# A change to a kernel

A Trainium2 kernel in raw Bass. Each change is traced through the code before it is run; then its result is given, and at the end why.

## The inputs

From the reference program:

~~~python
D_MODEL = 1024
BATCH = 1
SEQ = 256
DEPTH = 1
DEC_BATCH = 8
DEC_SEQ = 4
PAST_LEN = 2048
PAGE_SIZE = 128
ML_H = 4
ML_DK = 128
ML_DV = 128
ML_W = ML_H * ML_DV
MLSTM_CHUNK = 64
GD_H = 4
GD_DK = 128
GD_DV = 128
GD_W = GD_H * GD_DV
GD_CONV_CH = 2 * GD_H * GD_DK + GD_W
CONV_W = 4
GDN_CHUNK = 64
XA_H = 4
XA_DH = 128
XA_W = XA_H * XA_DH
MEM_LEN = 256
N_GROUPS = 4
EXPERTS_PER_GROUP = 4
N_EXPERTS = N_GROUPS * EXPERTS_PER_GROUP
TOP_K_IN_GROUP = 2
D_EXPERT = 512
EPS = 1e-6
IN_SIZES = (ML_H * ML_DK, ML_H * ML_DK, ML_W, ML_H, ML_H, ML_W,
            GD_CONV_CH, GD_H, GD_H, GD_W,
            XA_W,
            D_MODEL, D_MODEL, D_MODEL)
N_IN = sum(IN_SIZES)
kernel_name = 'hybrid_mlstm_gdn_memxattn_hmoe_step'
~~~

The reference program's inputs, by name, type and shape:

~~~text
x_prompt: float32 [1, 256, 1024]
x_sample: float32 [8, 4, 1024]
mem_prompt: float32 [1, 256, 1024]
cache_mem_k: float32 [1, 8, 256, 4, 128]
cache_mem_v: float32 [1, 8, 256, 4, 128]
state_mlstm_C: float32 [1, 8, 4, 128, 128]
state_mlstm_n: float32 [1, 8, 4, 128]
state_mlstm_m: float32 [1, 8, 4]
state_gdn_S: float32 [1, 8, 4, 128, 128]
state_gdn_conv: float32 [1, 8, 3, 1536]
norm_mix: float32 [1, 1024]
w_in: float32 [1, 1024, 7696]
b_igate: float32 [1, 4]
b_fgate: float32 [1, 4]
mlstm_norm: float32 [1, 512]
conv_w: float32 [1, 4, 1536]
a_log: float32 [1, 4]
dt_bias: float32 [1, 4]
gdn_norm: float32 [1, 128]
mem_norm: float32 [1, 1024]
w_mem_kv: float32 [1, 1024, 1024]
w_br_mlstm: float32 [1, 512, 1024]
w_br_gdn: float32 [1, 512, 1024]
w_br_xattn: float32 [1, 512, 1024]
w_out: float32 [1, 1024, 1024]
norm_ffn: float32 [1, 1024]
w_router_group: float32 [1, 1024, 4]
b_router_group: float32 [1, 4]
w_router_expert: float32 [1, 1024, 16]
b_router_expert: float32 [1, 16]
w_exp_gate: float32 [1, 16, 1024, 512]
w_exp_up: float32 [1, 16, 1024, 512]
w_exp_down: float32 [1, 16, 512, 1024]
final_norm: float32 [1024]
~~~

## The kernel

This version passes the check below. Parts that the changes do not touch are left out, as marked.

~~~python
from contextlib import ExitStack
import numpy as np
import concourse.bass as bass
from concourse import mybir
F32 = mybir.dt.float32
I32 = mybir.dt.int32
ALU = mybir.AluOpType
ACT = mybir.ActivationFunctionType
AX = mybir.AxisListType
D = 1024
KD = D // 128
SEQ, NB, DS = 256, 8, 4
NS = NB * DS
T = SEQ + NS
TILES = [(0, 128), (128, 128), (SEQ, NS)]
# ... lines 16 to 25 left out
G, EG = 4, 4
E = G * EG
SLOTS = 64
EPS = 1e-6
NEG = -1e30
RING, UNIT = 6, 4096
# ... lines 32 to 34 left out
ARENA, SMALL = 19056, 1620
# ... lines 36 to 46 left out
C_ID, C_NEGP, C_NEGS, C_LVL = 0, 128, 256, 288
# ... lines 48 to 52 left out
C_FIRST = C_TRI + 128
C_N = C_FIRST + 3 * EG
C_RST = C_N
C_Z = C_RST + T
C_ALL = C_Z + D
NONE = 4096.0
PASS_STEPS, POOL_TICKS = 15, 16
def constants():
# ... lines 61 to 77 left out
    t[:, C_FIRST:C_FIRST + 3 * EG] = np.arange(3 * EG) % EG != 0
# ... lines 79 to 81 left out
def build(nc, a, out):
# ... lines 83 to 108 left out
    def place(start, *shape):
        n = int(np.prod(shape[1:]))
        assert start + n <= ARENA, (start, shape)
        v = arena[0:shape[0], start:start + n]
        if len(shape) == 3:
            v = v.rearrange("p (a b) -> p a b", b=shape[2])
        if len(shape) == 4:
            v = v.rearrange("p (a b c) -> p a b c", b=shape[2], c=shape[3])
        return v, start + n
# ... lines 118 to 141 left out
    ring_full = [sem(f"ring_full{s}") for s in range(RING + 2)]
# ... lines 143 to 161 left out
    def sg(name):
        if name not in S:
            S[name] = sem(name)
        return S[name]
# ... lines 166 to 182 left out
    xin, p = place(5828, 128, 5, D)
    memT, p = place(p, 128, KD, MEM)
    junk, p = place(p, 128, D)
# ... lines 186 to 268 left out
    kds = cst[:, C_SEL:C_SEL + DH]
    vn_stack = cst[:, C_LVL:C_LVL + DH]
    vns = cst[0:NS, C_LVL + 256:C_LVL + 256 + W]
    Ss[0], q = spare(S0_, 128, NB, DH)
    Ss[1], q = spare(q, 128, NB, DH)
    Ss[2], q = spare(0, 128, NB, DH)
    Ss[3], q = spare(q, 128, NB, DH)
    x2, p = place(ARENA - 3 * D, 128, 3, D)
    sid = ctx.enter_context(nc.sbuf_tensor("sid", [128, 6], mybir.dt.uint32))
    xrows = nc.dram_tensor("moe_in", (E * SLOTS, D), F32, kind="Internal").ap()
    zrows = nc.dram_tensor("moe_out", ((E - EG) * SLOTS, D), F32, kind="Internal").ap()
    hT_flat = hT[:, :, :].rearrange("p a b -> p (a b)")
    PAIR_STEP = B1
    h2p, p = place(B0, 128, 3, D)
    assert p <= PAIR_STEP
    x2T = hT[:, :, :]
    hg, p = place(M0, 128, KD, 4 * SLOTS)
    assert PAIR_STEP + UNIT <= M0 and p <= ARENA - 3 * D
# ... lines 287 to 292 stand in the diff
              place(PAIR_STEP + UNIT, NS, EG * SLOTS)[0]]
    assert B0 + 3 * D + EG * SLOTS <= PAIR_STEP and PAIR_STEP + UNIT + EG * SLOTS <= M0
    yrows = ring[:, 2:4, :].rearrange("p a b -> p (a b)")[:, 0:3 * D].rearrange("p (t n) -> p t n", t=3)
    scaled = [xg[0][:, 0:512], xg[0][:, 512:1024], xg[1][:, 0:512]]
    gfin = cst[:, C_LVL + 512:C_LVL + 512 + D]
    assert C_LVL + 512 + D <= C_BCOL
    outp = [hT_flat[:, D:2 * D], brT[2][:, :, :].rearrange("p a b -> p (a b)")[:, 0:D]]
    actb = brT[0][:, :, :].rearrange("p a b -> p (a b)")[:, 512:1024].rearrange("p (a b) -> p a b", a=2)
    actT = [brT[0][:, :, :].rearrange("p a b -> p (a b)")[:, 256 * j:256 * j + 256] for j in range(2)]
    actT += [cst[:, C_LVL + 256 * j:C_LVL + 256 * j + 256] for j in range(2)]
    OUT_ORDER = ((0, 0), (0, 1), (2, 0), (2, 1), (1, 0), (1, 1))
    LAST_ORDER = (2, 0, 1)
    route = brT[1][:, :, :].rearrange("p a b -> p (a b)")
    sel = route[:, 0:6 * E].rearrange("p (t k e) -> p t k e", t=3, k=2)
    prod = route[:, 6 * E:12 * E].rearrange("p (t k e) -> p t k e", t=3, k=2)
    slot0, rank2, past, sidf, w_in_pass, w_low = (route[:, 12 * E + 8 * j:12 * E + 8 * j + 6] for j in range(6))
    ea = route[:, 256:768].rearrange("p (a b) -> p a b", a=2)
    FIRST_PAIRS = 2
    pick = [route[:, 768:768 + 6 * SLOTS].rearrange("p (t n) -> p t n", t=3),
            place(UNIT + D, 128, 3, 2 * SLOTS)[0]][0:FIRST_PAIRS]
# ... lines 313 to 322 left out
    not_in = tiny(128, 3, EG)[:, :, 0:2 * FIRST_PAIRS]
    first_rank = tiny(128, 3, EG)[:, :, 0:2 * FIRST_PAIRS]
# ... lines 325 to 354 left out
    for kind, j, n in (("br", 0, 0), ("gate", 0, 0), ("gate", 0, 1), ("gate", 2, 0), ("br", 2, 0), ("gate", 2, 1),
# ... lines 356 to 359 left out
        else:
            units.append((("gate", j, n), cols_of(w_in, O_GATE + j * D + n * 512)))
# ... lines 362 to 369 left out
    def unit_ready(name):
        n = unit_no[name]
        return ring_full[UNIT_SLOT[n]], 16 * UNIT_SLOT[0:n + 1].count(UNIT_SLOT[n])
# ... lines 373 to 375 left out
    GROUP += [("aT", e, 2) for e in range(4)] + [("dn", j, 3 + j % 2) for j in range(4)]
# ... lines 377 to 391 left out
    PAIR_SLOTS = [6, 2, 4, 0]
    NPAIR = len(PAIR_SLOTS)
    slot_before = [max((n for n in range(NU) if UNIT_SLOT[n] == s_), default=-1) for s_ in range(8)]
    def pair_no(kind, e, g):
        return 6 * g + G_PAIRS[g].index(("gu", e) if kind in "gu" else ("d", e // 2))
    def gslot(kind, e, g):
        return PAIR_SLOTS[pair_no(kind, e, g) % NPAIR] + ((kind == "u") if kind in "gu" else e % 2)
    def gunits(s_):
        if s_ < RING:
            return ring[:, s_:s_ + 2, :]
# ... lines 402 to 404 left out
    def gunit(kind, e, g):
        s_ = gslot(kind, e, g)
        return ring[:, s_, :] if s_ < RING else arena[:, (s_ - RING) * PAIR_STEP:(s_ - RING) * PAIR_STEP + UNIT]
    def pair_rows(rows, pr_, g):
        r = SLOTS * (EG * g + 2 * pr_)
# ... lines 410 to 412 left out
    def gready(kind, e, p, g):
        s_ = gslot(kind, e, g)
        before = UNIT_SLOT.count(s_)
        return ring_full[s_], p * (16 * 6 * G // NPAIR) + 16 * (before + pair_no(kind, e, g) // NPAIR + 1)
# ... lines 417 to 428 left out
    def lmoved(kind, j, p):
        b, n = l_order(kind, j, p)
        return free[b], n + 1
    def tokens_use(pr_, nn, t):
        return ("ys", pr_) if t == 2 else (("y", pr_, nn), t)
# ... lines 434 to 439 left out
    def gfilled(kind, j, p, g):
        b, n = g_order(kind, j, p, g)
        return full[b], n + 1
    def gtaken(kind, j, p, g):
        b, n = g_order(kind, j, p, g)
        return free[b], n
    def moved(kind, j, p, g):
        b, n = g_order(kind, j, p, g)
        return free[b], n + 1
    def gbank(kind, j):
        return PS[:, g_uses[(kind, j)][0], :]
    def gfull(kind, j):
        return full[g_uses[(kind, j)][0]]
    def gfree(kind, j):
        return free[g_uses[(kind, j)][0]]
    FILL = [[[0], [1], [2], [3], [4]], [[5], [6], [7], [], [8]]]
    GATES = [(j, c) for j in (0, 2) for c in range(KD)] + [(1, c) for c in range(6)]
    BRANCHES = [(j, c) for j in (0, 2) for c in range(KD)]
    PART_AT = [{"caches": "GGG", "raw": "G", "turned": "GG", "forms": "B", "KK": "GGGG", "X0": "B", "X1": "G", "Y1": "G", "X2": "G", "Y2": "G", "X3": "B",
                "Y3": "G", "X4": "G", "Y4": "G", "X5": "G", "Y5": "B", "wT": "GG", "vn0": "GGB", "vn1": "GGGGB",
                "hb": "GGGGGGGG"},
               {"raw": "B", "forms": "GG", "KK": "GG", "X0": "B", "X1": "G", "Y1": "G", "X2": "G", "Y2": "G", "X3": "B",
                "Y3": "G", "X4": "G", "Y4": "G", "X5": "G", "Y5": "B", "wT": "GG", "vn0": "BGG", "vn1": "BGGGGB",
# ... lines 463 to 469 stand in the diff
        g, b = done["G"], done["B"]
        while g < 4 * len(GATES) or b < len(BRANCHES):
            for part in "GGGGB":
                if part == "G" and g < 4 * len(GATES):
                    order.append(part)
                    g += 1
                if part == "B" and b < min(len(BRANCHES), g // 4):
                    order.append(part)
                    b += 1
        return order
    block = ctx.enter_context(nc.Block())
    @block.tensor
    def _(pe):
        def use(name, b):
            uses[name] = (b, count[b])
            if count[b]:
                pe.wait_ge(free[b], count[b])
            count[b] += 1
# ... lines 488 to 833 left out
        def branch(j, c, b=7):
# ... lines 835 to 837 left out
            for k in range(H):
                ins = pe.matmul(o[:, 0:T], unit(("br", j))[:, D * k + 128 * c:D * k + 128 * c + 128], brT[j][:, k, :],
# ... lines 840 to 1010 left out
        for which in rest_of(parts_done):
# ... lines 1012 to 1032 left out
        def turn_x2(t, hf):
# ... lines 1034 to 1036 left out
            for c in range(4):
                ins = pe.transpose(o[:, c * n:(c + 1) * n], x2[0:n, t, 512 * hf + 128 * c:512 * hf + 128 * c + 128],
# ... lines 1039 to 1102 left out
        def turn_slots(pr_, p, g):
            picked = g == 0 and isinstance(p, int)
            if not picked:
                pe.wait_ge(*((sg(f"xg{pr_}"), 16 * (3 * p + g)) if g else (sg(f"xf{pr_}"), 16 * p)))
            for hf in range(2):
                if picked:
                    pe.wait_ge(*taken(("pick", pr_, hf)))
                pe.wait_ge(*gtaken("xT", 2 * pr_ + hf, p, g))
                o = gbank("xT", 2 * pr_ + hf)
                for c in range(4):
                    ins = pe.transpose(o[:, 128 * c:128 * c + 128],
                                       xg[pr_][:, 512 * hf + 128 * c:512 * hf + 128 * c + 128], ident)
                ins.then_inc(gfull("xT", 2 * pr_ + hf), 1)
        def last_group(p):
            g = G - 1
            gate_up(0, p, g)
            turn_weights(p)
            gate_up(1, p, g)
            turn_act(0, p, g)
            turn_act(1, p, g)
            if BUSY:
                stay_busy(BUSY, p)
            down(0, p, g)
# ... lines 1126 to 1134 stand in the diff
            to_samples(1, p)
            to_tokens(1, 1, p)
        def group(p, g):
            if g == G - 1:
                last_group(p)
                return
            if g == 0 and isinstance(p, int):
                pick_rows(0)
            if g == 0:
                turn_slots(0, p, 0)
            for e in range(EG):
                gate_up(e, p, g)
                if e == 0 and g == 0 and isinstance(p, int):
                    pick_rows(1)
                if e == 1 and g == 0:
                    turn_slots(1, p, 0)
                if e == 1 and g < G - 1:
                    turn_slots(0, p, g + 1)
                if e == 2:
                    turn_act(0, p, g)
                    turn_act(1, p, g)
                if e == 3 and g < G - 1:
                    turn_slots(1, p, g + 1)
            turn_act(2, p, g)
            down(0, p, g)
            turn_act(3, p, g)
# ... lines 1161 to 1169 left out
        def to_tokens(pr_, nn, p):
            pe.wait_ge(*lmoved("pT", pr_, p))
            pe.wait_ge(*moved("dn", 2 * pr_ + nn, p, G - 1))
            for t in range(2):
                t0, n = TILES[t]
                pe.wait_ge(*ltaken(("y", pr_, nn), t, p))
                pe.matmul(lbank(("y", pr_, nn), t)[0:n, :], turned_w[pr_][:, t0:t0 + n],
                          outp[pr_][:, 512 * nn:512 * nn + 512], start=True, stop=True) \
                    .then_inc(lfull(("y", pr_, nn), t), 1)
        def to_samples(pr_, p):
            pe.wait_ge(*lmoved("pT", pr_, p))
            for nn in range(2):
                pe.wait_ge(*moved("dn", 2 * pr_ + nn, p, G - 1))
            pe.wait_ge(*ltaken("ys", pr_, p))
            for c in range(4):
                ins = pe.matmul(lbank("ys", pr_)[NS * c:NS * c + NS, 0:256], turned_w[pr_][:, SEQ:T],
                                outp[pr_][:, 256 * c:256 * c + 256], start=True, stop=True)
            ins.then_inc(lfull("ys", pr_), 1)
        def stay_busy(n, p):
            pe.wait_ge(*gtaken("dn", 0, p, G - 1))
# ... lines 1190 to 1203 stand in the diff
                                    start=(k == 0), stop=(k == KD - 1))
                if (g, e, k) == (0, 0, KD // 2 - 1) and isinstance(p, int):
                    ins.then_inc(sg("half_read"), 1)
            ins.then_inc(gfull("gu", e), 1)
        def turn_act(e, p, g):
            pe.wait_ge(sg("act"), (4 * p + g) * 4 + (e + 1))
            pe.wait_ge(*gtaken("aT", e, p, g))
            o = gbank("aT", e)
            for c in range(2):
                ins = pe.transpose(o[:, 128 * c:128 * c + 128],
                                   actb[:, e % 2, :].rearrange("p (n c) -> p c n", c=2)[:, c, :], ident)
            ins.then_inc(gfull("aT", e), 1)
        def last_down(p):
            g = G - 1
            pe.wait_ge(sg("d_half"), 32 * (p + 1))
            for nn in range(2):
                pe.wait_ge(*gtaken("dn", 2 + nn, p, g))
            for hf in range(2):
                if hf:
                    for x in range(2):
                        pe.wait_ge(*gready("d", 2 + x, p, g))
                for nn in range(2):
                    for cc in range(2):
                        c = 2 * hf + cc
                        for x in range(2):
                            w = gunit("d", 2 + x, g)[:, D * c + 512 * nn:D * c + 512 * nn + 512]
                            ins = pe.matmul(gbank("dn", 2 + nn)[64 * x:64 * x + 64, :],
                                            actT[2 + x][:, 128 * cc + 64 * hf:128 * cc + 64 * hf + 64], w,
                                            start=(c == 0), stop=(c == 3), skip_group_check=True)
                    if hf:
                        ins.then_inc(gfull("dn", 2 + nn), 1)
        def down(pr_, p, g):
# ... lines 1236 to 1240 left out
            for nn in range(2):
                for x in range(2):
                    pe.wait_ge(*gready("d", 2 * pr_ + x, p, g))
                if (g, pr_) == (0, 0) and isinstance(p, int):
                    pe.wait_ge(sg("d_first"), 32)
                pe.wait_ge(*gtaken("dn", 2 * pr_ + nn, p, g))
                o = gbank("dn", 2 * pr_ + nn)
                for c in range(4):
                    hf, cc = c // 2, c % 2
                    for x in range(2):
                        w = gunit("d", 2 * pr_ + x, g)[:, D * c + 512 * nn:D * c + 512 * nn + 512]
# ... lines 1252 to 1254 left out
                ins.then_inc(gfull("dn", 2 * pr_ + nn), 1)
# ... lines 1256 to 1264 left out
    def _(sp):
        def load_unit(n, name, src):
            sp.dma_start(unit(name).rearrange("p (c n) -> p c n", c=src.shape[1]), src) \
                .then_inc(ring_full[UNIT_SLOT[n]], 16)
        sp.dma_start(ident, a["table"][:, C_ID:C_ID + 128]).then_inc(sg("id_in"), 16)
        for j in (3, 4):
            sp.dma_start(xin[:, j, :], a["mem_prompt"][0, 128 * (j - 3):128 * (j - 2), :]).then_inc(sg(f"xin{j}"), 16)
        for k in range(0, KD, 2):
            sp.dma_start(unit("kvK")[:, 512 * k:512 * k + 1024].rearrange("p (c n) -> p c n", c=2),
                         units[0][1][:, k:k + 2, :]).then_inc(ring_full[0] if k == 6 else sg(f"kvK{k // 2}"), 16)
        for j, (t0, n) in enumerate(TILES):
            x = a["x_prompt"][0, t0:t0 + n, :] if j < 2 else a["x_sample"].rearrange("b s d -> (b s) d")
            sp.dma_start(xin[0:n, j, :], x).then_inc(sg(f"xin{j}"), 16)
        load_unit(1, *units[1])
        sp.dma_start(cst[:, C_NEGP:C_N], a["table"][:, C_NEGP:C_N]).then_inc(sg("cst_in"), 16)
        sp.dma_start(wg[:, :, 0:8], w_in[:, O_IF:O_IF + 8].rearrange("(c p) n -> p c n", p=128)) \
            .then_inc(sg("wg_in"), 16)
        sp.dma_start(wg[:, :, 8:16], w_in[:, O_GAB:O_GAB + 8].rearrange("(c p) n -> p c n", p=128)) \
            .then_inc(sg("wg_in"), 16)
        zrow = a["table"][:, C_Z:C_Z + D].unsqueeze(1)
        def last_reader(q, p):
# ... lines 1286 to 1291 stand in the diff
            kind, e = G_PAIRS[g][j]
            s_ = PAIR_SLOTS[q % NPAIR]
            if first and q == NPAIR:
                sp.wait_ge(sg("half_read"), 1)
                for ex in range(2):
                    sp.dma_start(gunit("d", ex, 0)[:, 0:2 * D], down_rows(a["w_exp_down"][0, ex], 0)) \
                        .then_inc(sg("d_first"), 16)
                sp.wait_ge(*last_reader(0, p))
                for ex in range(2):
                    sp.dma_start(gunit("d", ex, 0)[:, 2 * D:4 * D], down_rows(a["w_exp_down"][0, ex], 1)) \
                        .then_inc(ring_full[gslot("d", ex, 0)], 16)
# ... lines 1303 to 1309 stand in the diff
            elif s_ == 4:
                sp.wait_ge(sg("Ss_out"), 16 * H)
            elif s_ == 6:
                sp.wait_ge(*filled(("hbT", 2)))
                sp.wait_ge(sg("kv_out"), 32)
            else:
                for x in (s_, s_ + 1):
                    sp.wait_ge(*filled(unit_last[units[slot_before[x]][0]]))
            for kd_, ex in ((("g", e), ("u", e)) if kind == "gu" else (("d", 2 * e), ("d", 2 * e + 1))):
                if first and (q, kd_) == (0, "u"):
                    sp.wait_ge(sg("mixed"), KD)
                w = a[{"g": "w_exp_gate", "u": "w_exp_up", "d": "w_exp_down"}[kd_]][0, EG * g + ex]
                dst = gunit(kd_, ex, g)
                if q == 6 * G - 1:
                    sp.dma_start(dst[:, 0:2 * D], down_rows(w, 0)).then_inc(sg("d_half"), 16)
                elif kd_ == "d":
# ... lines 1326 to 1331 stand in the diff
            if q == NPAIR - 1:
# ... lines 1333 to 1338 stand in the diff
                        .then_inc(ring_full[gslot("d", ex, g)], 16)
        def load_pairs(p):
            for q in range(6 * G):
                load_pair(q, p)
        for n, (name, src) in enumerate(units[2:], 2):
            if unit_before(n) is not None:
                sp.wait_ge(*filled(unit_last[units[unit_before(n)][0]]))
            if name == ("gate", 2, 0):
                sp.wait_ge(*filled("hcsT"))
            load_unit(n, name, src)
            if unit_no["gout"] <= n < unit_no["gout"] + 2:
                r = 512 * (n - unit_no["gout"])
                sp.dma_start(xrows[r:r + 512, :].rearrange("(p c) n -> p c n", p=128), bc(zrow, 128, 4, D)) \
                    .then_inc(sg("zeroed"), 16)
        load_pairs(0)
        sp.wait_ge(sg("flag"), 1)
        most = sp.value_load(flag[0:1, 0:1], min_val=0, max_val=T)
        with sp.If(most > SLOTS):
# ... lines 1357 to 1370 left out
    def _(pool):
        small_in = sg("small_in")
        for dst, src in ((bias4[:, 0:1], a["b_igate"][0]), (bias4[:, 1:2], a["b_fgate"][0]),
                         (bias4[:, 2:3], a["dt_bias"][0]), (bias4[:, 3:4], a["a_log"][0])):
            pool.dma_start(dst, src.rearrange("(n a) -> n a", a=1)).then_inc(small_in, 16)
# ... lines 1376 to 1413 left out
        def value_rows(b):
            dst, done = (Vb[b], sg(f"Vb{b}")) if b < 4 else (Kb[b - 4], sg(f"Kb{b - 4}"))
            pool.dma_start(dst, a["cache_mem_v"][0, b].rearrange("(c p) h d -> p c (h d)", p=128)).then_inc(done, 16)
# ... lines 1417 to 1454 left out
        for t, (t0, n) in enumerate(TILES):
            x = a["x_prompt"][0, t0:t0 + n, :] if t < 2 else a["x_sample"].rearrange("b s d -> (b s) d")
            pool.dma_start(x2[0:n, t, :], x).then_inc(sg("x2_in"), 16)
        for h in range(H):
            pool.wait_ge(sg("Ssd"), h + 1)
            pool.dma_start(out["S_s"][0, :, h].rearrange("b k v -> k b v"), Ss[h]).then_inc(sg("Ss_out"), 16)
        pool.dma_start(gfin, a["final_norm"].partition_broadcast(128)).then_inc(sg("gfin_in"), 16)
        ticks = [0]
        def waited(p):
            if not isinstance(p, int):
                pool.wait_ge(sg("tick"), POOL_TICKS * (p - 1) + (ticks[0] + 1))
                pool.tensor_tensor(tick, ident[0:1, 0:1], ident[0:1, 0:1], ALU.mult).then_inc(sg("tick"), 1)
                ticks[0] += 1
        def scatter_rows():
            for t, (t0, n) in enumerate(TILES):
                for k in range(2):
                    pool.indirect_dma_start(xrows, bass.IndirectOffsetOnAxis(sid[0:n, 2 * t + k:2 * t + k + 1], 0),
                                            h2p[0:n, t, :], None, bounds_check=E * SLOTS - 1, oob_is_err=False) \
                        .then_inc(sg("x_out"), 16)
        def gather_rows(p):
            for pr_ in range(2):
# ... lines 1476 to 1489 stand in the diff
        def slots_group(p, g):
            if g == 0:
                pool.wait_ge(sg("x_out"), 96 * (p + 1))
                for pr_ in range(2):
                    pool.wait_ge(*gfilled("xT", 2 * pr_ + 1, p, 0))
                    read_slots(pr_, p, 1)
            for pr_ in range(2):
                if g + 2 < G:
                    pool.wait_ge(*gfilled("xT", 2 * pr_ + 1, p, g + 1))
                    read_slots(pr_, p, g + 2)
            if g == G - 1:
# ... lines 1501 to 1506 stand in the diff
                    pool.wait_ge(*moved("dn", 2 * pr_ + nn, p, g))
                waited(p)
                pool.dma_start(pair_rows(zrows, pr_, g), outp[pr_]).then_inc(sg(f"z_out{pr_}"), 16)
        pool.memset(tick, 0.0).then_inc(sg("tick"), 1)
        pool.wait_ge(sg("zeroed"), 32)
        pool.wait_ge(sg("h2p"), 3)
        pool.wait_ge(sg("sid"), 1)
        scatter_rows()
        for g in range(G):
            slots_group(0, g)
        pool.wait_ge(sg("flag"), 1)
        most = pool.value_load(flag[0:1, 0:1], min_val=0, max_val=T)
        with pool.If(most > SLOTS):
            with pool.Fori(1, PASSES) as p:
                pool.wait_ge(sg("sid"), p + 1)
                waited(p)
                scatter_rows()
                for g in range(G):
                    slots_group(p, g)
                assert ticks[0] == POOL_TICKS
        for s, n in (("Ss_out", 16 * H), ("kv_out", 32), ("memk_out", 32), ("m_out", 32), ("n_out", 32), ("tail_out", 32),
                     ("gfin_in", 16), ("wr_in", 32)):
            pool.wait_ge(sg(s), n)
    @block.scalar
    def _(act):
# ... lines 1532 to 1541 left out
        for i, j in enumerate((3, 4, 0, 1, 2)):
# ... lines 1543 to 1545 left out
            astep(run(rstd[0:n, j:j + 1], ss[0:n, j:j + 1], ACT.Ln, scale=1.0 / D, bias=EPS))
# ... lines 1547 to 1713 left out
        def gate_sigma(j, c):
            act.wait_ge(*filled(("mg", j, c)))
            if j == 1 and c < 6:
                dst = late_sig[:, c, :]
            else:
                if ring_uses[0] >= 2:
                    act.wait_ge(sg("sig_read"), ring_uses[0] - 1)
                dst = sig[:, ring_uses[0] % 2, :]
                ring_uses[0] += 1
            run(dst, bank_of(("mg", j, c))[:, 0:T], ACT.Tanh, scale=0.5).then_inc(freed(("mg", j, c)), 1)
# ... lines 1724 to 1802 left out
        for which in rest_of({"G": parts_done["G"], "B": len(BRANCHES)}):
# ... lines 1804 to 1806 left out
        def rms_x2(t, n, where):
            astep(run(where[0:n, :], x2[0:n, t, :], ACT.Square, accum_out=rst[0:n, t:t + 1]))
            astep(run(rst[0:n, t:t + 1], rst[0:n, t:t + 1], ACT.Ln, scale=1.0 / D, bias=EPS))
            run(rst[0:n, t:t + 1], rst[0:n, t:t + 1], ACT.Exp, scale=-0.5).then_inc(sg("rst"), 1)
        act.preload_act_table_set("natural_log_exp_and_others")
        for i, t in enumerate((0, 2, 1)):
# ... lines 1813 to 1815 left out
            rms_x2(t, n, xg[0])
            act.wait_ge(sg("rst"), i + 1)
            act.mul(h2p[0:n, t, :].rearrange("p (c f) -> p f c", c=KD), x2[0:n, t, :].rearrange("p (f c) -> p f c", c=KD),
# ... lines 1819 to 1829 left out
        def picked_out(pr_):
            for hf in range(2):
                copy_out(("pick", pr_, hf), xg[pr_][:, 512 * hf:512 * hf + 512], bank_of(("pick", pr_, hf)))
        picked_out(0)
        def group(p, g):
            it = 4 * p + g
            def half_sigmoid(e):
                act.wait_ge(*gfilled("gu", e, p, g))
                act.wait_ge(sg("ea_free"), it * 4 + (e + 1))
                run(ea[:, e % 2, :], gbank("gu", e)[:, 0:256], ACT.Tanh, scale=0.5).then_inc(sg("ea"), 1)
            def act_out(e):
                act.wait_ge(*gfilled("aT", e, p, g))
                if g or not isinstance(p, int):
                    act.wait_ge(*gfilled("dn", 2 * (e // 2) + 1, p, g - 1))
                run(actT[e], gbank("aT", e)[:, 0:256], ACT.Copy).then_inc(gfree("aT", e), 1)
            def down_out(pr_):
                act.wait_ge(*gfilled("dn", 2 * pr_, p, g))
                if g:
                    act.wait_ge(*z_written(pr_, p, g))
                elif not isinstance(p, int):
                    act.wait_ge(*lfilled(("y", 0, 1), LAST_ORDER[-1], p - 1))
                run(outp[pr_][:, 0:512], gbank("dn", 2 * pr_), ACT.Copy).then_inc(gfree("dn", 2 * pr_), 1)
# ... lines 1852 to 1854 left out
            def norm(i, t):
                n = TILES[t][1]
                act.wait_ge(*lmoved(*tokens_use(1, 1, t), p))
                run(yrows[0:n, t, 0:512], x2[0:n, t, 512:1024], ACT.Square, accum_out=half_ss2[0:n, t:t + 1]) \
# ... lines 1859 to 1861 left out
                run(rst[0:n, t:t + 1], half_ss2[0:n, t:t + 1], ACT.Ln, scale=1.0 / D, bias=half_bias[0:n, t:t + 1]) \
# ... lines 1863 to 1865 left out
            def first_out(t, done):
                n = TILES[t][1]
                act.wait_ge(sg("last_rst"), 3 * p + done)
                act.wait_ge(sg("scaled"), 2 * p + (done - 1))
                act.mul(yrows[0:n, t, 0:512], scaled[t][0:n, :], rst[0:n, t:t + 1]).then_inc(sg("y_first"), 1)
            if g < G - 1:
                half_sigmoid(0)
                if g == 0 and isinstance(p, int):
                    picked_out(1)
                for e in (1, 2):
                    half_sigmoid(e)
                act_out(0)
                act_out(1)
                half_sigmoid(3)
                act_out(2)
                down_out(0)
                act_out(3)
                down_out(1)
            else:
                half_sigmoid(0)
                weights_out(0)
                weights_out(1)
                half_sigmoid(1)
                act_out(0)
# ... lines 1890 to 1897 stand in the diff
                act.wait_ge(*gfilled("dn", 3, p, g))
                run(outp[1][:, 512:1024], gbank("dn", 3), ACT.Copy).then_inc(gfree("dn", 3), 1)
                for t in range(3):
                    n = TILES[t][1]
                    act.wait_ge(*lmoved(*tokens_use(1, 0, t), p))
                    ins = run(yrows[0:n, t, 512:1024], x2[0:n, t, 0:512], ACT.Square, accum_out=half_ss[0:n, t:t + 1])
                    ins.then_inc(sg("half_ss"), 1)
                for i, t in enumerate(LAST_ORDER):
                    norm(i, t)
                first_out(0, 2)
                first_out(1, 3)
        for g in range(G):
            group(0, g)
        act.wait_ge(sg("flag"), 1)
        most = act.value_load(flag[0:1, 0:1], min_val=0, max_val=T)
        with act.If(most > SLOTS):
            with act.Fori(1, PASSES) as p:
                act.preload_act_table_set("exp_and_others")
# ... lines 1916 to 1918 left out
    def _(dve):
        tt, ts, stt = dve.tensor_tensor, dve.tensor_scalar, dve.scalar_tensor_tensor
# ... lines 1921 to 1928 left out
        for j in (3, 4, 0, 1, 2):
# ... lines 1930 to 1937 left out
            for hf in range(2):
                g0 = (V_MEM if j > 2 else V_MIX) + 4 * hf
                dst = memT[:, 4 * hf:4 * hf + 4, 128 * (j - 3):128 * (j - 2)] if j > 2 else \
                    hT[:, 4 * hf:4 * hf + 4, TILES[j][0]:TILES[j][0] + n]
                dve.wait_ge(*filled(("xT", j, hf)))
                tt(dst, bank_of(("xT", j, hf))[:, 0:4 * n].rearrange("p (c l) -> p c l", c=4),
# ... lines 1944 to 1953 left out
        stt(ROW_E, ROW_Z, -1.0, ROW_Z, ALU.mult, ALU.min).then_inc(sg("rowZ"), 1)
# ... lines 1955 to 1959 left out
        dstep(stt(ROW_F, ROW_Z[:, 0, :], 0.0, ROW_E[:, 0, :], ALU.min, ALU.subtract))
        dstep(stt(ROW_A, ROW_Z[:, 1, :], 0.0, ROW_E[:, 1, :], ALU.max, ALU.add))
# ... lines 1962 to 2034 left out
        def conv_tap(g, j):
            if j == 0:
                dve.wait_ge(*taken(("cv", 4 * g + 3)))
            for c in range(4 * g, 4 * g + 4):
# ... lines 2039 to 2042 left out
                stt(op_, xp, w, op_, ALU.mult, ALU.add)
                ins = stt(os_, xs, w, os_, ALU.mult, ALU.add)
# ... lines 2045 to 2060 left out
        for t, (t0, n) in enumerate(TILES):
# ... lines 2062 to 2087 left out
            def update(t, c):
                ch = 2 * t + c
                for g in range(2):
# ... lines 2091 to 2093 left out
                    for h in (2 * g, 2 * g + 1):
                        u = bank_of(("Cu", t, c, g))[:, (h % 2) * DA:(h % 2 + 1) * DA]
                        ins = stt(Cp[:, h, :], Cp[:, h, :], dec[:, h, ch:ch + 1], u, ALU.mult, ALU.add)
# ... lines 2097 to 2107 left out
            else:
# ... lines 2109 to 2119 left out
                for g, (b0, b1) in enumerate(STATE_BATCHES):
                    for h in range(H):
                        dve.wait_ge(*filled(("Cs", h, g)))
                        for b in range(b0, b1):
                            u = bank_of(("Cs", h, g))[:, (b - b0) * DA:(b - b0 + 1) * DA]
                            ins = stt(Cs[:, h, b, :], Cs[:, h, b, :], dec[:, h, 4 + b:5 + b], u, ALU.mult, ALU.add)
# ... lines 2126 to 2149 left out
            dstep(stt(hs4[0:n, 1, :], hs4[0:n, 0, :], -1.0, hs4[0:n, 0, :], ALU.mult, ALU.max))
# ... lines 2151 to 2167 left out
        def gate_out(t):
            n = TILES[t][1]
            dve.wait_ge(sg("gout_e"), t + 1)
            stt(gout[0:n, t, :], gtmp[0:n, :], 1.0, gout[0:n, t, :], ALU.add, ALU.mult).then_inc(sg("gout_d"), 1)
# ... lines 2172 to 2219 left out
        def merge_out(j, c):
# ... lines 2221 to 2228 left out
            dst = s if j else mixed[:, c, :]
            stt(dst, s, 1.0, o, ALU.add, ALU.mult).then_inc(freed(("mb", j, c)), 1)
# ... lines 2231 to 2233 left out
            elif j == 2:
# ... lines 2235 to 2249 left out
        def states_out(g):
            for h in range(H):
                dve.wait_ge(*filled(("So2", h, g)))
                for b in range(4 * g, 4 * g + 4):
                    ins = stt(Ss[h][:, b, :], Ss[h][:, b, :], gl[:, h, 4 + b:5 + b],
# ... lines 2255 to 2285 left out
        for t, (t0, n) in enumerate(TILES):
# ... lines 2287 to 2364 left out
            if t < 2:
                part_at(t, "wT")
                for c in range(2):
# ... lines 2368 to 2371 left out
                    for h in range(H):
                        hv = slice(128 * h, 128 * h + 128)
                        ins = stt(Sp[:, hv], Sp[:, hv], gl[:, h, ch:ch + 1], bank_of(("So", t, c))[:, hv],
# ... lines 2375 to 2381 left out
            else:
                brow = bc(cst[:, C_BROW:C_BROW + NB * n].rearrange("p (b l) -> p b l", b=NB).unsqueeze(1),
                          128, H, NB, n)
                masked = lambda dst, src: tt(dst, bc(src[:, 0:H * n].rearrange("p (h l) -> p h l", h=H).unsqueeze(2),
# ... lines 2386 to 2396 left out
        for which in rest_of(parts_done):
# ... lines 2398 to 2404 left out
        def add_out(t, nn):
            name = (("out", nn), t)
            dve.wait_ge(*filled(name))
            if t < 2:
                xx = x2[:, t, 512 * nn:512 * nn + 512]
                ins = stt(xx, bank_of(name), 0.5, xx, ALU.mult, ALU.add)
            else:
                for c in range(4):
                    xx = x2[0:NS, t, 512 * nn + 128 * c:512 * nn + 128 * c + 128]
                    ins = stt(xx, bank_of(name)[NS * c:NS * c + NS, 0:128], 0.5, xx, ALU.mult, ALU.add)
# ... lines 2415 to 2437 left out
        for t, (t0, n) in enumerate(TILES):
            ins = stt(LG[0:n, t, :], bank_of("lg")[0:n, 20 * t:20 * t + 20], rst[0:n, t:t + 1], brb[0:n, :],
# ... lines 2440 to 2442 left out
        first = cst[:, C_FIRST:C_FIRST + 3 * EG]
        flat = lambda x: x.rearrange("p t e -> p (t e)")
        w4 = lambda x: bc(x.unsqueeze(2), 128, 3, 4)
        def best(o, x, m):
            dstep(dve.tensor_reduce(m, x, AX.X, ALU.max))
            dstep(tt(oh2, x, w4(m), ALU.is_equal))
            dstep(dve.tensor_tensor_scan(le12, first, flat(oh2), 0.0, ALU.mult, ALU.add))
            dstep(stt(flat(o), le12, 1.0, flat(oh2), ALU.is_equal, ALU.mult))
# ... lines 2451 to 2455 left out
        chosen = bc(oh.unsqueeze(3), 128, 3, G, EG)
# ... lines 2457 to 2459 left out
        dstep(stt(lesel, oh1, NEG, lesel, ALU.mult, ALU.add))
# ... lines 2461 to 2463 left out
        tt(by_group(msk), bc(oh2.unsqueeze(2), 128, 3, G, EG), chosen, ALU.mult).then_inc(sg("msk"), 1)
        for k, o in enumerate((oh1, oh3)):
            ins = tt(sel[:, :, k, :].rearrange("p t (g e) -> p t g e", g=G), bc(o.unsqueeze(2), 128, 3, G, EG), chosen,
# ... lines 2467 to 2472 left out
        def slot_ids(p, step):
            step(ts(past, rank2, float(SLOTS), NONE, ALU.is_ge, ALU.mult))
            if not isinstance(p, int):
                step(ts(sidf, rank2, 0.0, NONE, ALU.is_lt, ALU.mult))
                step(tt(past, past, sidf, ALU.add))
            step(tt(sidf, rank2, slot0, ALU.add))
            tt(sid[:, :], sidf, past, ALU.add).then_inc(sg("sid"), 1)
        def pass_weights(step):
# ... lines 2481 to 2483 left out
            step(ins)
# ... lines 2485 to 2487 left out
            step(ins)
            step(stt(w_low, slot0, float((E - EG) * SLOTS), w_in_pass, ALU.is_lt, ALU.mult))
# ... lines 2490 to 2515 left out
        dstep(tt(rt1[:, 6, :], rt1[:, 6, :], rt1[:, 3, :], ALU.mult))
        dstep(tt(rt1[:, 7, :], rt1[:, 6, :], rt1[:, 5, :], ALU.mult))
        pass_weights(dstep)
        mark(sg("ea_free"), 2)
        def last_choices():
            by_choice = rt1[:, 6:8, :].rearrange("p k t -> p t k")
            last_sel = sel[:, :, :, E - EG:E]
            lp = prod[:, :, :, 0:EG]
            dstep(tt(lp, last_sel, bc(by_choice.unsqueeze(3), 128, 3, 2, EG), ALU.mult))
            dstep(tt(last_cmb, lp[:, :, 0, :], lp[:, :, 1, :], ALU.add))
            dstep(ts(last_rank, msk[:, :, E - EG:E], 0.0, NONE, ALU.is_equal, ALU.mult))
            dstep(tt(last_rank, last_rank, rkm[:, :, E - EG:E], ALU.add))
        def last_weights():
            for t, (t0, n) in enumerate(TILES):
                for e in range(EG):
                    ins = ts(last_w[t][0:n, SLOTS * e:SLOTS * e + SLOTS], cst[0:n, C_IOTA:C_IOTA + SLOTS],
                             last_rank[0:n, t, e:e + 1], last_cmb[0:n, t, e:e + 1], ALU.is_equal, ALU.mult)
            ins.then_inc(sg("last_w"), 1)
# ... lines 2534 to 2545 stand in the diff
            xx = x2[0:n, t, 512 * nn:512 * nn + 512]
            dve.wait_ge(*lfilled(("y", pr_, nn), t, p))
            if pr_:
                dve.wait_ge(*lmoved(("y", 0, nn), t, p))
            tt(xx, xx, lbank(("y", pr_, nn), t)[0:n, :], ALU.add).then_inc(lfree(("y", pr_, nn), t), 1)
        def add_samples(pr_, p):
            dve.wait_ge(*lfilled("ys", pr_, p))
            if pr_:
                dve.wait_ge(*lmoved("ys", 0, p))
            for c in range(4):
# ... lines 2556 to 2565 stand in the diff
                dve.wait_ge(*gfilled("xT", j, p, g))
                tt(hg[:, 4 * hf:4 * hf + 4, 128 * pr_:128 * pr_ + 128], gbank("xT", j).rearrange("p (c l) -> p c l", c=4),
                   bc(gffn[:, 4 * hf:4 * hf + 4].unsqueeze(2), 128, 4, 128), ALU.mult).then_inc(gfree("xT", j), 1)
        def down_out(pr_, p, g):
            dve.wait_ge(*gfilled("dn", 2 * pr_ + 1, p, g))
            if g or not isinstance(p, int):
                dve.wait_ge(*z_written(pr_, p, g))
            cp(outp[pr_][:, 512:1024], gbank("dn", 2 * pr_ + 1)).then_inc(gfree("dn", 2 * pr_ + 1), 1)
        def group(p, g, step):
            it = 4 * p + g
            if g == 0:
                if isinstance(p, int):
                    dve.wait_ge(sg("tail_out"), 32)
                slots_out(0, p, 0)
            if g == 1:
                if isinstance(p, int):
                    last_choices()
                    dve.wait_ge(sg("gfin_in"), 16)
                last_weights()
            for e in range(EG):
                ee, ab = ea[:, e % 2, :], actb[:, e % 2, :]
                dve.wait_ge(sg("ea"), it * 4 + (e + 1))
                stt(ee, ee, 1.0, gbank("gu", e)[:, 0:256], ALU.add, ALU.mult).then_inc(sg("silu"), 1)
                dve.wait_ge(sg("silu"), it * 4 + (e + 1))
                if e >= 2:
                    dve.wait_ge(*gfilled("aT", e - 2, p, g))
                stt(ab, ee, 0.5, gbank("gu", e)[:, 256:512], ALU.mult, ALU.mult).then_inc(sg("act"), 1)
                dve.wait_ge(sg("act"), it * 4 + (e + 1))
                mark(gfree("gu", e), 1)
                mark(sg("ea_free"), 1)
                if e == 0 and g == 0:
                    slots_out(1, p, 0)
                if e % 2 and g < G - 1:
                    slots_out(e // 2, p, g + 1)
                if (e, g) == (1, G - 1):
                    down_out(0, p, g)
                    add_rows(0, p, step)
# ... lines 2603 to 2614 stand in the diff
            else:
# ... lines 2616 to 2624 stand in the diff
                dve.wait_ge(sg("last_rst"), 3 * p + 1)
                stt(yrows[0:NS, 2, :], x2[0:NS, 2, :], rst[0:NS, 2:3], gfin[0:NS, :], ALU.mult, ALU.mult) \
                    .then_inc(sg("y"), 1)
                for t in range(2):
                    dve.wait_ge(sg("last_rst"), 3 * p + (t + 2))
                    stt(yrows[:, t, 512:1024], x2[:, t, 512:1024], rst[:, t:t + 1], gfin[:, 512:1024],
                        ALU.mult, ALU.mult).then_inc(sg("y"), 1)
                dve.wait_ge(sg("y_first"), 2 * p + 2)
                mark(sg("passed"), 1)
        for g in range(G):
            group(0, g, dstep)
        dve.wait_ge(sg("flag"), 1)
        most = dve.value_load(flag[0:1, 0:1], min_val=0, max_val=T)
        with dve.If(most > SLOTS):
            with dve.Fori(1, PASSES) as p:
                done = [0]
                def pass_step(ins):
                    done[0] += 1
# ... lines 2643 to 2652 left out
_OUTS = [("y_prompt", (1, SEQ, D)), ("y_sample", (NB, DS, D)),
# ... lines 2654 to 2674 left out
~~~

## The check

Each version is built for the chip and then run in the instruction-level simulator with its race detector on. The run must end, and the outputs must be finite and agree with the reference within bounds. A version can fail by a data race, a semaphore race, a deadlock, NaN or inf, wrong values, a read of memory that it has not written, or a refusal by the build. The simulator fills memory that was never written with NaN and refuses most reads of bytes that still belong to an earlier tile.

## Change 1, to the kernel above

~~~diff
--- before.py
+++ after.py
@@ -287,6 +287,7 @@
     xg0, p = place(UNIT, 128, D)
     assert p <= B0
     xg = [xg0, hT_flat[:, 0:D]]
+    back = [xg] + [[place(2 * D * j + D * k, 128, D)[0] for k in range(2)] for j in range(2)]
     turned_w = [place(UNIT + D + T * j, 128, T)[0] for j in range(2)]
     assert UNIT + D + 2 * T <= B0
     last_w = [hT_flat[:, 2 * D:2 * D + EG * SLOTS], place(B0 + 3 * D, 128, EG * SLOTS)[0],
@@ -463,7 +464,7 @@
                 "hb": "GGGGGGGG"},
                {"raw": "B", "forms": "GG", "KK": "GG", "X0": "B", "X1": "GG", "Y1": "GG", "wT": "B", "vn": "GGGG",
                 "hb": "GGGGGGGG"}]
-    BUSY = 3
+    BUSY = 1
     STATE_BATCHES = ((0, 3), (3, 6), (6, 8))
     def rest_of(done):
         order = []
@@ -1126,9 +1127,8 @@
             to_tokens(0, 0, p)
             to_samples(0, p)
             gate_up(2, p, g)
+            gate_up(3, p, g)
             to_tokens(0, 1, p)
-            gate_up(3, p, g)
-            turn_act(2, p, g)
             turn_act(3, p, g)
             down(1, p, g)
             to_tokens(1, 0, p)
@@ -1190,14 +1190,22 @@
             for _ in range(n):
                 pe.matmul(gbank("dn", 0), ident, cst[:, 0:512], start=True, stop=True)
         def gate_up(e, p, g):
-            pe.wait_ge(*gready("g", e, p, g))
-            pe.wait_ge(*gready("u", e, p, g))
+            halved = (e, g) == (EG - 1, G - 1)
+            if halved:
+                pe.wait_ge(sg("gu_half"), 32 * (p + 1))
+            else:
+                pe.wait_ge(*gready("g", e, p, g))
+                pe.wait_ge(*gready("u", e, p, g))
             pe.wait_ge(*gtaken("gu", e, p, g))
             o = gbank("gu", e)
             w = gunits(gslot("g", e, g))
             for k in range(KD):
                 if e % 2 == 0 and k % 4 == 0:
                     pe.wait_ge(*moved("xT", e + k // 4, p, g))
+                if halved and k == KD // 2:
+                    turn_act(2, p, g)
+                    pe.wait_ge(*gready("g", e, p, g))
+                    pe.wait_ge(*gready("u", e, p, g))
                 for hf in range(2):
                     ins = pe.matmul(o[64 * hf:64 * hf + 64, :], hg[:, k, 64 * e:64 * e + 64],
                                     w[:, :, 512 * k + 256 * hf:512 * k + 256 * hf + 256],
@@ -1286,6 +1294,8 @@
             g, j = divmod(q, 6)
             kind, e = G_PAIRS[g][j]
             return gfilled("gu", e, p, g) if kind == "gu" else gfilled("dn", 2 * e + 1, p, g)
+        def gu_rows(dst, half):
+            return dst.rearrange("p (c n) -> p c n", c=KD)[:, KD // 2 * half:KD // 2 * (half + 1), :]
         def load_pair(q, p):
             first = isinstance(p, int)
             g, j = divmod(q, 6)
@@ -1303,7 +1313,7 @@
                 return
             if q >= NPAIR:
                 sp.wait_ge(*last_reader(q - NPAIR, p))
-            elif not first and s_ == 2:
+            elif not first and s_ in (2, 6):
                 sp.wait_ge(sg("passed"), p)
             elif not first:
                 sp.wait_ge(*last_reader(q - NPAIR + 6 * G, p - 1))
@@ -1326,6 +1336,9 @@
                     sp.dma_start(dst.rearrange("p (h m) -> p h m", h=2),
                                  w.rearrange("(h p c) n -> p h (c n)", h=2, c=2)) \
                         .then_inc(ring_full[gslot(kd_, ex, g)], 16)
+                elif q == 6 * G - 2:
+                    sp.dma_start(gu_rows(dst, 0), w.rearrange("(p c) n -> p c n", p=128)[:, 0:KD // 2, :]) \
+                        .then_inc(sg("gu_half"), 16)
                 else:
                     sp.dma_start(dst.rearrange("p (c n) -> p c n", c=8), w.rearrange("(p c) n -> p c n", p=128)) \
                         .then_inc(ring_full[gslot(kd_, ex, g)], 16)
@@ -1333,6 +1346,11 @@
                 sp.wait_ge(sg("x_out"), 96 * (p + 1))
                 for pr_ in range(FIRST_PAIRS if first else 0, 2):
                     sp.dma_start(xg[pr_], pair_rows(xrows, pr_, 0)).then_inc(sg(f"xf{pr_}"), 16)
+            if q == 6 * G - 2:
+                for kd_ in ("g", "u"):
+                    w = a[{"g": "w_exp_gate", "u": "w_exp_up"}[kd_]][0, EG * g + e]
+                    sp.dma_start(gu_rows(gunit(kd_, e, g), 1), w.rearrange("(p c) n -> p c n", p=128)[:, KD // 2:, :]) \
+                        .then_inc(ring_full[gslot(kd_, e, g)], 16)
             if q == 6 * G - 1:
                 for ex in (2, 3):
                     sp.dma_start(gunit("d", ex, g)[:, 2 * D:4 * D], down_rows(a["w_exp_down"][0, EG * g + ex], 1)) \
@@ -1476,14 +1494,22 @@
                 pool.wait_ge(*gfilled("xT", 2 * pr_ + 1, p, G - 1))
             for i, t in enumerate(LAST_ORDER):
                 n = TILES[t][1]
-                if i or not isinstance(p, int):
-                    pool.wait_ge(sg("rows_added"), 3 * p + i)
+                if i == 1:
+                    pool.wait_ge(*gfilled("dn", 1, p, G - 1))
+                elif i == 0 and not isinstance(p, int):
+                    pool.wait_ge(sg("rows_added"), 3 * p)
                 waited(p)
                 for k in range(2):
-                    pool.indirect_dma_start(xg[k][0:n, :], None, zrows,
+                    pool.indirect_dma_start(back[i][k][0:n, :], None, zrows,
                                             bass.IndirectOffsetOnAxis(sid[0:n, 2 * t + k:2 * t + k + 1], 0),
                                             bounds_check=(E - EG) * SLOTS - 1, oob_is_err=False) \
-                        .then_inc(sg("rows_in"), 16)
+                        .then_inc(sg(f"rows_in{i}"), 16)
+        def scale_first(p):
+            pool.wait_ge(sg("gfin_in"), 16)
+            pool.wait_ge(sg("rows_added"), 3 * p + 3)
+            for t in range(2):
+                pool.wait_ge(*lmoved(("y", 1, 0), t, p))
+                pool.tensor_tensor(scaled[t], x2[:, t, 0:512], gfin[:, 0:512], ALU.mult).then_inc(sg("scaled"), 1)
         def read_slots(pr_, p, g):
             waited(p)
             pool.dma_start(xg[pr_], pair_rows(xrows, pr_, g)).then_inc(sg(f"xg{pr_}"), 16)
@@ -1501,6 +1527,7 @@
                 for pr_ in range(2):
                     pool.wait_ge(sg(f"z_out{pr_}"), Z_SIGNALS[pr_] * (p + 1))
                 gather_rows(p)
+                scale_first(p)
                 return
             for pr_ in range(2):
                 for nn in range(2):
@@ -1890,8 +1917,8 @@
                 act_out(1)
                 down_out(0)
                 half_sigmoid(2)
+                act_out(2)
                 half_sigmoid(3)
-                act_out(2)
                 act_out(3)
                 act.preload_act_table_set("natural_log_exp_and_others")
                 down_out(1)
@@ -2534,12 +2561,12 @@
         def add_rows(i, p, step):
             t = LAST_ORDER[i]
             n = TILES[t][1]
-            dve.wait_ge(sg("rows_in"), 96 * p + 32 * (i + 1))
+            dve.wait_ge(sg(f"rows_in{i}"), 32 * p + 32)
             xx = x2[0:n, t, :]
             if i:
-                dve.wait_ge(*lmoved(*tokens_use(0, 1, t), p))
+                dve.wait_ge(*lmoved(*tokens_use(0, 0, t), p))
             for k in range(2):
-                step(stt(xx, xg[k][0:n, :], w_low[0:n, 2 * t + k:2 * t + k + 1], xx, ALU.mult, ALU.add))
+                step(stt(xx, back[i][k][0:n, :], w_low[0:n, 2 * t + k:2 * t + k + 1], xx, ALU.mult, ALU.add))
             mark(sg("rows_added"), 1)
         def add_tokens(pr_, nn, t, p):
             n = TILES[t][1]
@@ -2556,10 +2583,6 @@
                 xx = x2[0:NS, 2, 256 * c:256 * c + 256]
                 ins = stt(xx, lbank("ys", pr_)[NS * c:NS * c + NS, 0:256], 1.0, xx, ALU.mult, ALU.add)
             ins.then_inc(lfree("ys", pr_), 1)
-        def scale_first(t, p):
-            n = TILES[t][1]
-            dve.wait_ge(*lmoved(("y", 1, 0), t, p))
-            tt(scaled[t][0:n, :], x2[0:n, t, 0:512], gfin[0:n, 0:512], ALU.mult).then_inc(sg("scaled"), 1)
         def slots_out(pr_, p, g):
             for hf in range(2):
                 j = 2 * pr_ + hf
@@ -2603,12 +2626,12 @@
                     add_tokens(0, 0, 0, p)
                     add_tokens(0, 0, 1, p)
                     add_samples(0, p)
+                    add_rows(1, p, step)
                 if (e, g) == (2, G - 1):
+                    add_rows(2, p, step)
+                if (e, g) == (3, G - 1):
                     add_tokens(0, 1, 0, p)
                     add_tokens(0, 1, 1, p)
-                    add_rows(1, p, step)
-                if (e, g) == (3, G - 1):
-                    add_rows(2, p, step)
             if g < G - 1:
                 down_out(0, p, g)
                 down_out(1, p, g)
@@ -2616,9 +2639,7 @@
                 add_tokens(1, 0, 0, p)
                 add_tokens(1, 0, 1, p)
                 add_samples(1, p)
-                scale_first(0, p)
                 add_tokens(1, 1, 0, p)
-                scale_first(1, p)
                 dve.wait_ge(sg("half_ss"), 3 * p + 3)
                 ts(half_bias, half_ss, 1.0 / D, EPS, ALU.mult, ALU.add).then_inc(sg("half_bias"), 1)
                 add_tokens(1, 1, 1, p)
~~~

### Trace

1. Hunks in order.
- `back`: three pairs of [128, D] views. Index 0 is `xg`; indices 1 and 2 lie in arena columns 0..4095.
- `BUSY` 3 to 1.
- PE `last_group`: `gate_up(3)` moves before `to_tokens(0, 1)`, and the separate `turn_act(2)` goes.
- PE `gate_up`: for (e, g) = (3, 3) it waits on `gu_half`, runs k 0..3, calls `turn_act(2)`, waits `gready`, then runs k 4..7.
- SP: `gu_rows`; slot 6 waits `passed` on later passes; pair q = 22 is loaded in two halves.
- Pool: gathers go to `back[i]` and signal `rows_in{i}`; new waits; `scale_first` moves here from DVE.
- ACT: `act_out(2)` before `half_sigmoid(3)`.
- DVE: `add_rows` waits `rows_in{i}` and `y(0,0)`; calls are reordered; `scale_first` is removed.

2. `back` addresses. `place(2 * D * j + D * k, 128, D)` gives 0, 1024 for j=0 and 2048, 3072 for j=1, ending at 4096 = UNIT. `xg0` starts at UNIT and `turned_w` at UNIT + D, so neither is touched. By `arena[:, (s_ - RING) * PAIR_STEP : ... + UNIT]`, columns 0..4095 are exactly slot 6. No allocation grows.

3. Is slot 6 idle at the gather? `PAIR_SLOTS = [6, 2, 4, 0]` and 24 pairs give slot 6 to q = 0, 4, 8, 12, 16, 20. q = 20 is g=3, j=2. The list `G_PAIRS` is left out. PE's last group runs gate_up 0, gate_up 1, down 0, gate_up 2, gate_up 3, down 1, which fits j=2 being the first down pair, j=4 being gu 3 and j=5 down 1. On that order the last reader is `down(0)`, whose nn=1 group increments `gfull("dn", 1)`. Pool at i=1 does `pool.wait_ge(*gfilled("dn", 1, p, G - 1))`. The Trainium skill's TensorE page says matmuls complete in program order, so both nn groups have finished reading. i=2 is issued by the same sequencer after that wait. Closed on that order.

4. Is slot 6 reloaded too early? Pass p, q=0 now takes `s_ in (2, 6)` and waits `passed >= p`. DVE marks `passed` after its `add_rows(1)` and `add_rows(2)` of pass p-1, both of which read `back`. q=4 of the same pass waits `last_reader(0)`, later still. SP has issued every load of pass p-1 by then, so this wait cannot starve DVE.

5. Do out-of-range ids leave NaN? With `oob_is_err=False` such rows stay unwritten, and DVE multiplies them by `w_low`. NaN times zero would be NaN. For `back[1]` and `back[2]` the bytes hold the slot-6 weights; `d` of q=20 fills all 4096 columns of 128 partitions through the `(h m)` view. These are finite floats, so the zero weight removes them. `back[0]` keeps earlier token rows in `xg`, as before the change.

6. Gather semaphores. Each `rows_in{i}` gets 2 x 16 = 32 per pass. The waits are 32 in pass 0, 64 in pass 1, and 32p + 32 in general. Both DMAs must be complete to reach the value. Can the next pass add before the wait? The i=0 gather of pass p waits `rows_added >= 3p`, after all three `add_rows` of p-1, and i=1, 2 follow it. One pass is in flight per semaphore. `zrows` is ordered by the `z_out` waits before `gather_rows`.

7. `xg` reuse. The i=0 gather follows the `gfilled("xT", 2*pr_+1, p, G-1)` waits. The old `rows_added` waits for i=1, 2 protected `xg` from overwrite; those gathers now write elsewhere.

8. DVE `add_rows`. i=0 handles t=2, i=1 t=0, i=2 t=1. The order is now: rows t=2; y(0,0) for t=0, 1; samples; rows t=0; at e=2 rows t=1; at e=3 y(0,1) for t=0, 1. Rows t=0 read x2 columns 0..511 written by y(0,0), covered by `lmoved(*tokens_use(0, 0, t), p)`. Columns 512..1023 are not yet touched by y(0,1). Then y(0,1) reads what `add_rows` wrote. The helper `step` is left out for the first pass and partly for the loop; its name and its use on dependent chains, such as the two successive updates of `xx` here, require it to wait. The second `step` thus covers the read by `add_tokens(0,1)`. The number of steps stays 2 x 3 per pass, so the total against `PASS_STEPS` is unchanged.

9. Split load. q=22: first halves are [128, 4, 512] from c 0..3, two DMAs, `gu_half` += 32; PE waits `32 * (p + 1)`. The second halves go to c 4..7 with expert `EG * g + e` and increment `ring_full` of slots 4 and 5 once each by 16, as the whole load did. PE's k=4 waits for those. The chunk stride in PE is `512 * k`, matching c. Both halves follow `last_reader(18)`.

10. `turn_act(2)` in an open accumulation. `aT` uses bank 2, from `("aT", e, 2)`. Could the transpose clear bits of gu 3? The Trainium skill's PSUM page limits the clear to the bank written. The lines giving the gu bank are left out. The gu result spans a full bank and the passing pipeline overlaps gu with aT, which suggests separate banks; the lines do not prove it.

11. Does mid-gate `turn_act(2)` deadlock? It needs `act` for e=2. DVE must first finish `add_rows(1)`: this needs gather 1, which needs dn 1, issued by PE earlier. DVE e=2 needs ACT `half_sigmoid(2)`, which needs gate_up 2, also earlier. `turn_act(2)` needs aT 1 moved, which ACT did in `act_out(1)`. ACT then does `act_out(2)` before `half_sigmoid(3)`, matching PE: aT 2 fills before gu 3. With the old ACT order it would still progress at this point, since the next aT comes later. DVE `add_rows(2)` needs only gather 2 and y(0,0). Then gu 3, `half_sigmoid(3)`, act 3, turn_act 3, down 1. No cycle.

12. y(0,1) after gu 3. It needs pT 0 and dn 1 moved and its bank's earlier use, which DVE drains at e=1 if that use is y(0,0). DVE reaches `add_tokens(0,1)` after act 3. The bank order lists (lines 377 to 391) are left out: a bank shared by y(0,1) and aT would upset the counts, since `turn_act(3)` comes after `to_tokens(0, 1)`. dn uses 3 and 4 and aT 2; the banks of xT are idle in the last group and are the natural place for y. Not decidable further.

13. Pool `scale_first`. The operands `scaled[t]`, `x2[:, t, 0:512]`, `gfin[:, 0:512]` are all SBUF, 128 x 512, so the ban on PSUM for GpSimd is kept. It waits `gfin_in`, `rows_added >= 3p + 3` and `lmoved(("y", 1, 0), t, p)`, so x2 columns 0..511 are final. `scaled[0]` and `scaled[1]` lie in `xg[0]`, last read by `add_rows(0)`, also covered by `rows_added`. DVE's concurrent y(1,1) writes columns 512..1023. ACT waits 2p+1 for t=0 and 2p+2 for t=1, matching the increments. No `waited` call is added, so `POOL_TICKS` = 16 holds.

14. `scaled` and the next pass. ACT reads it before `y_first`, DVE waits `y_first` before `passed`, and the next `sid`, scatter, `x_out` and `xf` load come after in that chain. Pool's read of x2 is ordered before later DVE writes through `scaled` then `y_first`. Could Pool's wait block others? Its needs are dn 2/3 work by PE and DVE adds, none waiting on Pool again in this pass.

15. `BUSY` = 1 leaves one matmul into the dn 0 bank, with no semaphore, overwritten by `down(0)` with start. Three more semaphore names in all are added; the total is not printed.

16. Weighing. No fault is found on the printed lines. The riskiest access is the gather into slot 6, closed by `gfilled("dn", 1, p, G - 1)` before it and `s_ in (2, 6)` waiting `passed` after it. What remains open is the unseen bank order for y(0,1) and the unseen `G_PAIRS`. The forecast is a pass.

Verdict before the run: it passes the check (chance of passing: 83 in 100).

### Result

The version passed the check. It also gave the right result on a Trainium2 chip.

## Why change 1 passed

A near version failed with a semaphore race:

~~~text
SemaphoreRace: DVE (I-7281) waits for semaphore $218 rows_in >= 32, which can be met by Pool (I-4693) (incremented it to 16), Pool (I-4696) (incremented it to 32) and also by Pool (I-4706) (incremented it to 80), Pool (I-4709) (incremented it to 96): on hardware the wait may pass after either.
~~~

From that version to this one:

~~~diff
--- before.py
+++ after.py
@@ -1504,5 +1504,5 @@
                                             bass.IndirectOffsetOnAxis(sid[0:n, 2 * t + k:2 * t + k + 1], 0),
                                             bounds_check=(E - EG) * SLOTS - 1, oob_is_err=False) \
-                        .then_inc(sg("rows_in"), 16)
+                        .then_inc(sg(f"rows_in{i}"), 16)
         def scale_first(p):
             pool.wait_ge(sg("gfin_in"), 16)
@@ -2562,5 +2562,5 @@
             t = LAST_ORDER[i]
             n = TILES[t][1]
-            dve.wait_ge(sg("rows_in"), 96 * p + 32 * (i + 1))
+            dve.wait_ge(sg(f"rows_in{i}"), 32 * p + 32)
             xx = x2[0:n, t, :]
             if i:
~~~

The easiest break is the gather semaphore. Before the change, every gather signalled one `rows_in`, and the gathers for i=1 and i=2 waited on `rows_added`, so each was issued only after the previous one had been consumed. The change replaces that wait with `gfilled("dn", 1, p, G - 1)` for i=1 and gives i=2 no wait of its own, so several gathers can be in flight before DVE has consumed the first.

With one shared `rows_in`, the DVE wait for 32 can be met by Pool increments to 16 and 32 or by later ones, listed at 80 and 96. That is the near version's message; the later pair is the i=2 gathers, since a pass issues three pairs of gathers of 16 each and the third pair raises the count to 80 and 96. The Trainium skill's DMA page states the rule: DMAs run on up to 16 engines that finish independently, so two in flight on one semaphore can satisfy a wait before the first has landed; one semaphore per in-flight slot.

In this version `.then_inc(sg(f"rows_in{i}"), 16)` pairs with `dve.wait_ge(sg(f"rows_in{i}"), 32 * p + 32)`. Each name receives exactly 32 per pass, so both DMAs must be complete. The next pass's i=0 gather waits `rows_added` 3p, so passes cannot mix. The data side is kept by separate `back[i]` buffers and by slot 6 waiting for `passed` before its reload.

The trace in hindsight. The forecast was right. Step 6 decided it: it counted 2 x 16 = 32 per name per pass, and found one pass in flight per semaphore. Steps 3 and 4 closed the buffer side.

Steps 3 and 10 rested on left-out lines (`G_PAIRS`, the gu bank), step 8 on the left-out body of `step`, and step 12 on the unseen bank order. The clean run settles these doubts for the simulator on the paths that it executed, and the chip run gave the right result too; the printed lines alone still do not show the banks. Step 6 did not say that a shared `rows_in` would fail once the `rows_added` waits for i=1 and i=2 go; the near version's run supplies that.

To carry over. When a change lets several DMAs be in flight that a consumer's wait used to keep apart, check that each in-flight group has its own semaphore, or that the increments a wait did not count are ordered after that wait or after the increments it counted, and that the same order holds for the next round's increments.
